# Two-layer token mixer: convolution and recurrent state, then spatially gated MLP

A Trainium2 kernel in Tile, and a series of changes to it. Each change is traced through the code, then its result is given.

The kernel runs 1024 prompt tokens and 64 sample tokens (8 samples of 8) through two layers and a final norm, and keeps activations mostly as `P` by `T` tiles in the 31-slot tag `ft`. Most projections split each operand into a high and a low F32R part and sum three TensorE products per contraction block in PSUM, while ScalarE and VectorE evacuate, activate and split. In layer 0, generators such as `states` and `decode` advance between matmul groups; `decode` computes each sample's recurrent output and its new state `s0`. In layer 1, `pair_units` forms two 128-column blocks from seven products of block sums, `mixed` and `ready` apply the spatial gate, and a last loop over nine token tiles adds the residual and normalises. Recorded dependencies between tiles order the engines, and a tile waits for a slot of its tag at its first write.

## The inputs

The reference program's inputs, by name, type and shape:

~~~text
x_prompt: float32 [1, 1024, 1024]
x_sample: float32 [8, 8, 1024]
state_conv: float32 [1, 8, 30, 1024]
state_hgrn: float32 [1, 8, 8, 128, 128]
norm_ab: float32 [1, 1024]
w_in_ab: float32 [1, 1024, 7168]
conv_w: float32 [1, 31, 1024]
conv_b: float32 [1, 1024]
ln_a_g: float32 [1, 1024]
ln_a_b: float32 [1, 1024]
lb_logits: float32 [2, 1024]
onorm_b: float32 [1, 8, 128]
w_out_ab: float32 [1, 2048, 1024]
norm_c: float32 [1, 1024]
w_in_c: float32 [1, 1024, 6144]
ln_c_g: float32 [1, 2048]
ln_c_b: float32 [1, 2048]
w_s: float32 [1, 8, 128, 128]
b_s: float32 [1, 8, 128]
w_out_c: float32 [1, 2048, 1024]
final_norm: float32 [1024]
~~~

## The kernel

This version passes the check below. Parts that the changes do not touch are left out, as marked.

~~~python
from collections import deque
from contextlib import ExitStack
import concourse.bass as bass
import concourse.tile as tile
from concourse import mybir
from concourse.masks import make_identity
from concourse._compat import with_exitstack
F32 = mybir.dt.float32
F32R = mybir.dt.float32r
I32 = mybir.dt.int32
AF = mybir.ActivationFunctionType
ALU = mybir.AluOpType
P = 128
D = 1024
NPR = 1024
NSB = 8
NSS = 8
NS = NSB * NSS
T = NPR + NS
HT = T // 2
KD = D // P
PIECES = ((0, 368), (368, 352), (720, 368))
FIRST = ((0, 256), (256, 416), (672, 416))
CW = 31
EPS = 1e-6
NFT = 31
AHEAD = 2
LAG = 1
PACE = 1.06
OUT_GAPS = (2, 3, 2, 4, 3, 3, 3, 3)
# ... lines 31 to 39 left out
):
    nc = tc.nc
    cst = ctx.enter_context(tc.tile_pool(name="cst", bufs=1))
    ftp = ctx.enter_context(tc.tile_pool(name="ftp", bufs=NFT))
    wrp = ctx.enter_context(tc.tile_pool(name="wrp", bufs=2))
    whp = ctx.enter_context(tc.tile_pool(name="whp", bufs=3))
    mmp = ctx.enter_context(tc.tile_pool(name="mmp", bufs=4, space=bass.MemoryType.PSUM))
    axp = ctx.enter_context(tc.tile_pool(name="axp", bufs=4, space=bass.MemoryType.PSUM))
    only0 = ExitStack()
    cs0 = only0.enter_context(tc.tile_pool(name="cs0", bufs=1))
    smp = only0.enter_context(tc.tile_pool(name="smp", bufs=2))
    def ft(name, dt=F32, shape=(P, T)):
        return ftp.tile(list(shape), dt, tag="ft", name=name)
    def ta(name, shape, dt=F32):
        return smp.tile(list(shape), dt, tag="a", bufs=5, name=name)
    def tb(name, shape, dt=F32):
        return smp.tile(list(shape), dt, tag="b", bufs=10, name=name)
    def tall(name):
        t = ta(name, [P, 256])
        nc.gpsimd.memset(t[NS:P, :], 0.0)
        return t
    def th(name, shape, dt=F32):
        return smp.tile(list(shape), dt, tag="h", bufs=6, name=name)
    def ps_mm(name):
        return mmp.tile([P, 512], F32, tag="mm", name=name)
    def ps_ax(name):
        return axp.tile([P, 512], F32, tag="ax", name=name)
    def dscr(name, n, w=T, p=P):
        return [tc.dram_tile([p, w], F32, name=f"{name}{i}") for i in range(n)]
# ... lines 69 to 72 left out
    def counted(f):
        def g(**kw):
            n = 1
            for d_ in kw["out"].shape[1:]:
                n *= d_
            clk["dve"] += 0.13 + n / 960
            return f(**kw)
        return g
# ... lines 81 to 92 left out
    def rows(t):
        return P if t < 8 else NS
    ident = cst.tile([P, P], F32, name="ident")
    make_identity(nc, ident)
    epsc = cst.tile([P, 1], F32, name="epsc")
    nc.vector.memset(epsc, EPS)
    warm = cst.tile([P, 1], F32, name="warm")
    act(out=warm, in_=epsc, func=AF.Sqrt)
    w0, w1 = w_in_ab[0], w_in_c[0]
    wo0, wo1 = w_out_ab[0], w_out_c[0]
    def split(hi, lo, src):
        act(out=hi, in_=src, func=AF.Copy)
        tt_op(out=lo, in0=src, in1=hi.bitcast(F32), op=ALU.subtract)
    def wload(spec):
        kind, w2d, rws, c0 = spec
        shape = {"u": [P, 8, P], "h": [P, 4, 256], "q": [P, 2, 512], "qf": [P, 2, 512],
                 "hf": [P, 4, 256]}[kind]
        nk, nc_ = shape[1:]
        raw = wrp.tile(shape, F32, tag="wr", name="wr")
        load(out=raw, in_=w2d[rws * P:(rws + nk) * P, c0:c0 + nc_].rearrange("(k p) c -> p k c", p=P))
        return raw, shape, kind in ("qf", "hf")
    def wsplit(rw):
        raw, shape, roomy = rw
        if not roomy:
            hi = whp.tile(shape, F32R, tag="wh", name="wh")
            lo = whp.tile(shape, F32R, tag="wl", name="wl")
        else:
            hi, lo = ft("fwh", F32R, shape), ft("fwl", F32R, shape)
        split(hi, lo, raw)
        return hi, lo
    VAL, GLU, AGT, QC, FC, IC, BGT = (1024 * i for i in range(7))
    wspecs = []
    def plan_u(w2d, c0):
        wspecs.append(("u", w2d, 0, c0))
    def plan_h(w2d, c0, r0=0, n=2):
        for q in range(n):
            wspecs.append(("h", w2d, r0 + 4 * q, c0))
# ... lines 130 to 157 left out
    def pump():
        if len(wraw) < 2 and wspecs:
            wraw.append((wload(wspecs.popleft()), clk["tick"]))
        if wraw and len(wready) + wuse[0] < 3 and clk["tick"] - wraw[0][1] >= 2:
            wready.append(wsplit(wraw.popleft()[0]))
    def prefetch(n):
        while len(wready) < n and (wraw or wspecs):
            wready.append(wsplit(wraw.popleft()[0] if wraw else wload(wspecs.popleft())))
    def wget(n=1, ahead=None):
        prefetch(n if here["manual"] else n + AHEAD)
        wuse[0] = n
        return [wready.popleft() for _ in range(n)]
# ... lines 170 to 183 left out
    nab = cst.tile([P, 8], F32, name="nab")
    pst = ps_ax("pst")
    nc.tensor.transpose(pst[:, 0:8], gr, ident[0:8, 0:8])
    nc.vector.tensor_copy(out=nab, in_=pst[:, 0:8])
    def rsqrt_cols(dst, src, scale):
        tsc(out=dst, in0=src, scalar1=scale, scalar2=EPS, op0=ALU.mult, op1=ALU.add)
        act(out=dst, in_=dst, func=AF.Sqrt)
        nc.vector.reciprocal(out=dst, in_=dst)
    ss0 = cst.tile([P, 9], F32, name="ss0")
# ... lines 193 to 197 left out
    def squares(grp):
        for t in grp:
            n = rows(t)
            sc_ = ss0[0:n, t:t + 1]
            if t % 2 == 1:
                stt(out=junk[0][0:n, 0:D], in0=xt[t][0:n, :], scalar=1.0, in1=xt[t][0:n, :],
                    op0=ALU.mult, op1=ALU.mult, accum_out=sc_)
            else:
                act(out=junk[1][0:n, 0:D], in_=xt[t][0:n, :], func=AF.Square, accum_out=sc_)
# ... lines 207 to 238 left out
    def begun(i, j):
        c0, cn = FIRST[j]
        ps = ps_mm("ps")
        wh, wl = wfirst[i]
        for k in range(KD):
            mm(ps[:, 0:cn], wh[:, k, :], xh[k][:, c0:c0 + cn], start=(k == 0), stop=False)
            mm(ps[:, 0:cn], wh[:, k, :], xl[k][:, c0:c0 + cn], start=False, stop=False)
            mm(ps[:, 0:cn], wl[:, k, :], xh[k][:, c0:c0 + cn], start=False, stop=(k == KD - 1))
        early[i, j] = ps
    def gated_first(i, j):
        c0, cn = FIRST[j]
        act(out=sigs[i][:, c0:c0 + cn], in_=early.pop((i, j))[:, 0:cn], func=AF.Sigmoid)
# ... lines 251 to 278 left out
    oner = cst.tile([P, P], F32R, name="oner")
# ... lines 280 to 283 left out
    def select(t, pattern, base, cm):
        nc.gpsimd.affine_select(out=t, in_=t, pattern=pattern, compare_op=ALU.is_ge,
                                fill=0.0, base=base, channel_multiplier=cm)
# ... lines 287 to 289 left out
    mcaus = cs0.tile([P, P], I32, name="mcaus")
    bmf = cst.tile([NS, NSB], F32, name="bmf")
# ... lines 292 to 294 left out
    bm4 = cs0.tile([96, 4], F32, name="bm4")
# ... lines 296 to 299 left out
    msamp = cs0.tile([NS, NS], I32, name="msamp")
    mblk = cst.tile([NS, NSB], I32, name="mblk")
    scm = cs0.tile([P, 512 + NS], F32, name="scm")
# ... lines 303 to 305 left out
    repl = cst.tile([P, 16, NSS], F32, name="repl")
    sct = []
    for g in range(2):
        t = cs0.tile([P, 4, P], F32, name=f"sct{g}")
        nc.gpsimd.memset(t, 0.0)
        sct.append(t)
    scts = cs0.tile([P, NS], F32, name="scts")
    nc.gpsimd.memset(scts, 0.0)
    wsb = cst.tile([P, NSB, NSS], F32, name="wsb")
# ... lines 315 to 327 left out
    prm = cst.tile([P, nrow], F32, name="prm")
    cwt = cs0.tile([P, CW, KD], F32, name="cwt")
# ... lines 330 to 333 left out
    lbt = cs0.tile([P, 4, KD], F32, name="lbt")
    tail = ft("tail", F32R, (P, KD, P))
    def col(o, i):
        return prm[:, o + i:o + i + 1]
# ... lines 338 to 371 left out
    def lbc(r, h):
        return lbt[:, r, h:h + 1]
    gens, pend = [], deque()
    bg = deque()
    def step():
        for g in list(gens):
            try:
                next(g)
            except StopIteration:
                gens.remove(g)
    def slot(ev, us, steps=True):
        while pend:
            pend.popleft()()
# ... lines 385 to 395 left out
        clk["dve"] = max(clk["dve"], clk["pe"] - 1.0)
    def unit_w(wks, ah, al, evac, pieces=PIECES, every=1):
        n_k = len(wks)
        for j, (c0, cn) in enumerate(pieces):
# ... lines 400 to 408 left out
            else:
                evac(c0, cn, ps[:, 0:cn])
    def unit(ah, al, evac, pieces=PIECES):
        (wh, wl), = wget()
        unit_w([(wh[:, k, :], wl[:, k, :]) for k in range(KD)], ah, al, evac, pieces)
    def tails(ah, al):
        t = ft("tail", F32R, (P, KD, P))
        for k in range(KD):
            nc.vector.tensor_copy(out=t[:, k, 0:NS], in_=ah[k][:, NPR:T].bitcast(F32))
            nc.vector.tensor_copy(out=t[:, k, NS:P], in_=al[k][:, NPR:T].bitcast(F32))
        return t
    def token_unit(ah, al, tail, evac):
        ws = wget(2)
        def w(k):
            return ws[k // 4][0][:, k % 4, :], ws[k // 4][1][:, k % 4, :]
        def done(ev, us):
            if here["manual"]:
                here["pre"] = False
                slot(ev, us)
            else:
                ev()
# ... lines 430 to 446 left out
        def last():
            tl = ta("tl", [NS, 256])
            act(out=tl, in_=ps[NS:P, 0:256], func=AF.Copy)
            tt_op(out=tl, in0=ps[0:NS, 0:256], in1=tl, op=ALU.add)
            return tl
        def tail_out(tl):
            evac(8, NS, tl)
            yield
        if here["manual"]:
            done(lambda: gens.append(tail_out(last())), 1.7)
        else:
            evac(8, NS, last())
    def token_wide(ah, al, tail, evac, tail_first):
        ws = wget(4)
        def w(k):
            return ws[k // 2][0][:, k % 2, :], ws[k // 2][1][:, k % 2, :]
# ... lines 463 to 486 left out
        if not tail_first:
            decode()
    def act_evac(dst, func):
        return lambda a, n, ps: act(out=dst[:, a:a + n], in_=ps, func=func)
    def reload(src, name, dt=F32):
        t = ft(name, dt)
        load(out=t if dt == F32 else t.bitcast(F32), in_=src)
        return t
# ... lines 495 to 499 left out
    SW = CW - 1 + NSS
# ... lines 501 to 503 left out
    gens.append(params())
    def keep(dst, src):
        store(out=dst, in_=src)
        yield
# ... lines 508 to 527 left out
    def u_glu(i):
        if i >= 2:
            sigs[i] = ft("sg")
        for q in range(2):
            st = smp.tile([120, P], F32, tag="st", bufs=4, name="st")
# ... lines 533 to 542 left out
    def u_val(i):
# ... lines 544 to 546 left out
        ab_s = smp.tile([P, NSB, SW], F32, tag="abs", bufs=3, name="abs")
        def pre():
            pst = ps_ax("pst")
            for q in range(2):
                nc.tensor.transpose(pst[:, q * 120:(q + 1) * 120], sts.pop((i, q)), ident[0:120, 0:120])
            nc.vector.memset(ab[:, 0:CW - 1], 0.0)
            yield
            act(out=ab_s[:, :, 0:CW - 1], in_=pst[:, 0:240].rearrange("p (b r) -> p b r", r=CW - 1), func=AF.Copy)
        def evac(a, n, ps):
            pn = min(a + n, NPR) - a
            tt_op(out=ab[:, CW - 1 + a:CW - 1 + a + pn], in0=ps[:, 0:pn], in1=sg[:, a:a + pn], op=ALU.mult)
            if pn < n:
                tt_op(out=ab_s[:, :, CW - 1:], in0=ps[:, pn:n].rearrange("p (b s) -> p b s", s=NSS),
                      in1=sg[:, NPR:T].rearrange("p (b s) -> p b s", s=NSS), op=ALU.mult)
# ... lines 561 to 592 left out
    def chunks(t2):
        return ((t2[:, 0:NPR].rearrange("p (c s) -> p c s", s=64), 32, 16, 0),
                (t2[:, NPR:T].rearrange("p (c s) -> p c s", s=NSS), 4, 8, 16))
    def u_f(h):
        kk = ft("kk")
        hd[h] = {"k2": kk, "done": 0}
        def post():
# ... lines 600 to 612 left out
            sm = smp.tile([P, 4, 24], F32, tag="sm", bufs=4, name="sm")
# ... lines 614 to 625 left out
    def u_i(p):
        vr = {}
        vrows[p] = vr
        def evac(t, n, ps):
            if t == 8:
                vr[8] = tall("vs")
            else:
                if t % 4 == 0:
                    vr["w"] = ft("va", F32, (P, 4, 256))
                vr[t] = vr["w"][:, t % 4, :]
            act(out=vr[t][0:n, :], in_=ps, func=AF.Silu)
        token_unit(xh, xl, tail, evac)
    def u_q(h):
        q2 = ft("q2")
        hd[h]["q2"] = q2
        def evac(a, n, ps):
            tt_op(out=q2[:, a:a + n], in0=ps, in1=hd[h]["e1"][:, a:a + n], op=ALU.mult)
        unit(xh, xl, evac)
        hd[h]["o"] = ft("o")
        gens.extend([states(h, 0), states(h, 1), decode(h)])
    def states(h, g):
# ... lines 647 to 696 left out
        for b in range(4):
            bs = slice(b * P, (b + 1) * P)
            mm(op[:, bs], vr[4 * g + b][:, hs], sct[g][:, b, :], start=True, stop=s_in[b] is None)
            if s_in[b] is not None:
                mm(op[:, bs], s_in[b], q4[:, 2 * b:2 * b + 2, :].rearrange("p c s -> p (c s)"),
                   start=False, stop=True)
        yield
        act(out=o_t[:, g * 512:(g + 1) * 512], in_=op, func=AF.Copy)
        if g == 1:
            store(out=hgrn_prompt[0, 0, h], in_=d["s"])
        d["done"] += 1
    def decode(h):
        d = hd[h]
        k2, q2, sm, o_t = d["k2"], d["q2"], d["sm"], d["o"]
        hs = slice((h % 2) * P, (h % 2) * P + P)
        for _ in range(LAG):
            yield
        s0 = ft("s0", F32, (P, NSB, P))
        load(out=s0, in_=state_hgrn[0, :, h].rearrange("b d v -> d b v"))
        vs = vrows[h // 2][8]
        k3s, q4s = tb("k3s", [P, NS]), tb("q4s", [P, NS])
        for dst, src, r in ((k3s, k2, 1), (q4s, q2, 0)):
            tt_op(out=dst.rearrange("p (b s) -> p b s", s=NSS), in0=src[:, NPR:T].rearrange("p (b s) -> p b s", s=NSS),
                  in1=sm[:, r, 16:24, None].to_broadcast([P, NSB, NSS]), op=ALU.mult)
        sc = ps_ax("sc")
        mm(sc[0:NS, 0:NS], k2[:, NPR:T], q2[:, NPR:T], start=True, stop=True)
        v3s = []
        for q in range(2):
            rs = slice(32 * q, 32 * q + 32)
            v3 = tb("v3", [96, P], F32R)
            act(out=v3[0:32, :], in_=vs[rs, hs], func=AF.Copy)
            act(out=v3[32:64, :], in_=vs[rs, hs], func=AF.Copy)
            v3s.append(v3)
        yield
        vpred(out=scts[0:NS, :], mask=msamp, data=sc[0:NS, 0:NS])
        ks = ta("ks", [P, 2, 3, 32], F32R)
        k3q = k3s.rearrange("p (q r) -> p q r", q=2)
        act(out=ks[:, :, 0, :], in_=k3q, func=AF.Copy)
        act(out=ks[:, :, 2, :], in_=k3q, func=AF.Copy)
        for q in range(2):
            rs = slice(32 * q, 32 * q + 32)
            tt_op(out=v3s[q][64:96, :], in0=vs[rs, hs], in1=v3s[q][rs, :].bitcast(F32), op=ALU.subtract)
        yield
        tt_op(out=ks[:, :, 1, :], in0=k3q, in1=ks[:, :, 0, :].bitcast(F32), op=ALU.subtract)
        ksf = ks.rearrange("p q a r -> p q (a r)").bitcast(F32)
        kp = ps_ax("kp")
        for q in range(2):
            nc.tensor.transpose(kp[0:96, q * P:(q + 1) * P], ksf[:, q, :], ident)
        oi = ps_ax("oi")
        for q in range(2):
            for j in range(4):
                mm(oi[32 * j:32 * j + 32, q * P:(q + 1) * P], q4s[:, 32 * q:32 * q + 32], s0[:, 4 * q + j, :],
                   start=True, stop=True)
        vms = []
        for q in range(2):
            vm = th("vm", [96, 4, P], F32R)
            for b in range(4):
                act(out=vm[:, b, :], in_=v3s[q].bitcast(F32), func=AF.Copy, scale=bm4[:, b:b + 1])
            vms.append(vm)
        yield
        kts = ta("kts", [96, 2, P], F32R)
        act(out=kts.rearrange("p q d -> p (q d)"), in_=kp[0:96, 0:2 * P], func=AF.Copy)
        ot = [tb("ot", [P, P]) for _ in range(2)]
        for q in range(2):
            act(out=ot[q], in_=oi[:, q * P:(q + 1) * P], func=AF.Copy)
        op = ps_ax("op")
        mm(op[:, 0:NS], vs[:, hs], scts, start=True, stop=True)
        dps = [ps_ax("dp0"), ps_ax("dp1")]
        for q in range(2):
            mm(dps[q], kts[:, q, :], vms[q].rearrange("p b v -> p (b v)"), start=True, stop=True)
        for q in range(2):
            nc.tensor.transpose(op[:, NS + 160 * q:NS + 160 * q + P], ot[q], ident)
        yield
        act(out=o_t[:, NPR:T], in_=op[:, 0:NS], func=AF.Copy)
        tt_op(out=o_t[:, NPR:T].rearrange("p (q j s) -> p q j s", q=2, s=NSS),
              in0=op[:, NS:NS + 320].rearrange("p (q j s) -> p q j s", q=2, s=40)[:, :, :, 0:NSS],
              in1=o_t[:, NPR:T].rearrange("p (q j s) -> p q j s", q=2, s=NSS), op=ALU.add)
        for b in range(NSB):
            stt(out=s0[:, b, :], in0=s0[:, b, :], scalar=sm[:, 2, 16 + b:17 + b],
                in1=dps[b // 4][:, (b % 4) * P:(b % 4 + 1) * P], op0=ALU.mult, op1=ALU.add)
        d["done"] += 1
        yield
        store(out=hgrn_sample[0, :, h].rearrange("b d v -> d b v"), in_=s0)
    def u_bg(h):
        gt = ft("gt")
        unit(xh, xl, act_evac(gt, AF.Silu))
        gens.append(norm_b(h, gt))
    def norm_b(h, gt):
        d = hd[h]
        while d["done"] < 3 or not (here["pre"] or h >= 6):
            yield
        o_t = d["o"]
        sq = ft("sq")
        act(out=sq, in_=o_t, func=AF.Square)
        sh = ft("sh", F32R)
        act(out=sh, in_=sq, func=AF.Copy)
# ... lines 793 to 797 left out
        for a, n in PIECES:
            mp = ps_ax("mp")
            mm(mp[:, 0:n], oner, sh[:, a:a + n], start=True, stop=False)
            mm(mp[:, 0:n], oner, sl[:, a:a + n], start=False, stop=True)
            mps.append(mp)
        yield
        for (a, n), mp in zip(PIECES, mps):
            act(out=sq[:, a:a + n], in_=mp[:, 0:n], func=AF.Ln, scale=1.0 / P, bias=epsc)
        yield
        yield
        act(out=sq, in_=sq, func=AF.Exp, scale=-0.5)
        yield
        stt(out=o_t, in0=o_t, scalar=col(o_on, h), in1=sq, op0=ALU.mult, op1=ALU.mult)
        tt_op(out=gt, in0=gt, in1=o_t, op=ALU.mult)
        yield
        bh, bl = ft("bh", F32R), ft("bl", F32R)
# ... lines 814 to 820 left out
    def u_ag(i):
        agt = ft("agt")
        def evac(a, n, ps):
            act(out=agt[:, a:a + n], in_=ps, func=AF.Silu)
            if a + n == T:
                store(out=ag_d[i], in_=agt)
        unit(xh, xl, evac)
# ... lines 828 to 830 left out
    def y_ahead(i, ag=False):
        if i < KD:
            yrs[i] = reload(y_d[i], "yr")
            if ag:
                ags[i] = reload(ag_d[i], "agr")
# ... lines 836 to 872 left out
        def fin(a, n, mp):
            act(out=rs[:, a:a + n], in_=mp[:, 0:n], func=AF.Ln, scale=1.0 / D, bias=epsc)
# ... lines 875 to 902 left out
    def resid_load(m):
        xr = ft("xr", F32, (P, 8, P))
        load(out=xr, in_=xp2[:, m * P:(m + 1) * P].rearrange("(t p) c -> p t c", p=P))
        xrs = smp.tile([P, P], F32, tag="st", bufs=4, name="xrs")
        nc.gpsimd.memset(xrs[NS:P, :], 0.0)
        load(out=xrs[0:NS, :], in_=xs2[:, m * P:(m + 1) * P])
        xrl[m] = xr, xrs
# ... lines 910 to 914 left out
        def turn(t0, n):
            pst = ps_ax("pst")
            for o in range(0, n, P):
                src = xr[:, (t0 + o) // P, :] if n > NS else xrs
                nc.tensor.transpose(pst[:, o:o + P], src, ident)
            psts.append(pst)
        def out(j):
            t0, n = cuts[j]
            act(out=x1[m][:, t0:t0 + n], in_=psts[j][:, 0:n], func=AF.Copy)
# ... lines 924 to 933 left out
    def reload_b(j, to):
        to[0].append(reload(bh_d[j], "oh", F32R))
        to[1].append(reload(bl_d[j], "ol", F32R))
# ... lines 937 to 942 left out
            def reloads():
                for j in range(4):
                    reload_b(j, bhl)
                    if j in (1, 2):
                        yield
# ... lines 948 to 951 left out
    fn = tail = xh = xl = None
    def accum(xs):
        def evac(m):
            xm = xs[m]
            return lambda a, n, ps: tt_op(out=xm[:, a:a + n], in0=ps, in1=xm[:, a:a + n], op=ALU.add)
        return evac
    def out_part(ah, al, evac, ahead=None):
        for mg in range(4):
            (wh, wl), = wget()
            for s in range(2):
                m = 2 * mg + s
                if ahead is not None:
                    ahead(m)
                ms = slice(s * P, (s + 1) * P)
                unit_w([(wh[:, k, ms], wl[:, k, ms]) for k in range(4)], ah, al, evac(m), every=2)
    nxt = {}
    def fetch(ks, hd_, ld_):
        nxt[ks[0]] = ([], [])
        def ahead(m):
            if m < 4:
                nxt[ks[0]][0].append(reload(hd_[ks[m]], "oh", F32R))
                nxt[ks[0]][1].append(reload(ld_[ks[m]], "ol", F32R))
        return ahead
# ... lines 975 to 978 left out
    def ahead_x(m):
        if m >= 4:
            while m not in heads_done:
                step()
            reload_b(m, second)
        if m + 2 < KD:
            resid_load(m + 2)
        if m + 1 < KD:
            gens.append(resid(m + 1))
    def ready(n):
        while len(al) < n:
            step()
        return ah[n - 4:n], al[n - 4:n]
# ... lines 992 to 1010 left out
    sp1 = ctx.enter_context(tc.tile_pool(name="sp1", bufs=2))
    def fu(name, dt=F32, shape=(P, T)):
        return sp1.tile(list(shape), dt, tag="fu", bufs=3, name=name)
    def cx(name, dt=F32):
        return sp1.tile([P, HT], dt, tag="cx", bufs=4, name=name)
    def ta1(name, shape):
        return sp1.tile(list(shape), F32, tag="a", bufs=3, name=name)
    def tb1(name, shape):
        return sp1.tile(list(shape), F32, tag="b", bufs=6, name=name)
    def tw(name, shape):
        return sp1.tile(list(shape), F32, tag="tw", bufs=2, name=name)
# ... lines 1022 to 1025 left out
    def aside(n=1):
        while n and side:
            try:
                next(side[0])
                n -= 1
            except StopIteration:
                side.popleft()
    def normed(j, s2):
        c0, cn = PIECES[j]
        cs = slice(c0, c0 + cn)
        mp = ps_ax("mp")
        mm(mp[:, 0:cn], one1, s2, start=True, stop=True)
        rb = cx("rb")[:, 0:cn]
        act(out=rb, in_=mp[:, 0:cn], func=AF.Sqrt, scale=1.0 / D, bias=epsc)
        nc.vector.reciprocal(out=rb, in_=rb)
        for m in range(KD):
            xn = cx("xn")[:, 0:cn]
            stt(out=xn, in0=x1[m][:, cs], scalar=col(o_nc, m), in1=rb, op0=ALU.mult, op1=ALU.mult)
            act(out=xh[m][:, cs], in_=xn, func=AF.Copy)
            tt_op(out=xl[m][:, cs], in0=xn, in1=xh[m][:, cs].bitcast(F32), op=ALU.subtract)
            yield
    wq = wget(4)
    for j, (c0, cn) in enumerate(PIECES):
        cs = slice(c0, c0 + cn)
        s2 = tw("s2", [P, HT])[:, 0:cn]
        for m in range(KD):
            wh, wl = wq[m // 2]
            ms = slice(m % 2 * P, m % 2 * P + P)
            ps = ps_mm("ps")
            for k in range(4):
                mm(ps[:, 0:cn], wh[:, k, ms], bh[k][:, cs], start=(k == 0), stop=False)
                mm(ps[:, 0:cn], wh[:, k, ms], bl[k][:, cs], start=False, stop=False)
                mm(ps[:, 0:cn], wl[:, k, ms], bh[k][:, cs], start=False, stop=(k == 3))
            tt_op(out=x1[m][:, cs], in0=ps[:, 0:cn], in1=x1[m][:, cs], op=ALU.add)
            store(out=x1_d[m][:, cs], in_=x1[m][:, cs])
            if m == 0:
                act(out=s2, in_=x1[m][:, cs], func=AF.Square)
            else:
                sq = cx("sq")[:, 0:cn]
                act(out=sq, in_=x1[m][:, cs], func=AF.Square)
                tt_op(out=s2, in0=s2, in1=sq, op=ALU.add)
            aside()
        side.append(normed(j, s2))
    bh = bl = wq = wh = wl = None
    v_d = [dscr(f"v{g}_d", 4, 1024) for g in range(4)]
    vs_d = dscr("vs_d", 4, 512, NS)
    bst = cst.tile([P, 9, 4, 6], F32, name="bst")
    LO, HI = slice(0, HT), slice(HT, T)
    sums_h, sums_l = {}, {}
    diff = [ft("diff", F32, (P, 2, HT)) for _ in range(2)]
    def halves(i):
        def part(nm, k, cs):
            t = cx(nm)
            tt_op(out=t, in0=xh[k][:, cs].bitcast(F32), in1=xl[k][:, cs].bitcast(F32), op=ALU.add)
            return t
        def parted(r, t):
            if i % 2 == 0:
                sums_h[r, i // 2], sums_l[r, i // 2] = ft("sh", F32R, (P, 2, HT)), ft("sl", F32R, (P, 2, HT))
            h, l = sums_h[r, i // 2][:, i % 2, :], sums_l[r, i // 2][:, i % 2, :]
            act(out=h, in_=t, func=AF.Copy)
            tt_op(out=l, in0=t, in1=h.bitcast(F32), op=ALU.subtract)
        a21, s = part("a21", i, HI), part("a22", i + 4, HI)
        yield
        tt_op(out=s, in0=s, in1=a21, op=ALU.subtract)
        parted(1, s)
        yield
        a11 = part("a11", i, LO)
        tt_op(out=diff[i // 2][:, i % 2, :], in0=a11, in1=a21, op=ALU.subtract)
        yield
        stt(out=s, in0=s, scalar=-1.0, in1=a11, op0=ALU.mult, op1=ALU.subtract)
        parted(2, s)
        yield
        a12 = part("a12", i + 4, LO)
        stt(out=s, in0=s, scalar=-1.0, in1=a12, op0=ALU.mult, op1=ALU.subtract)
        parted(3, s)
        yield
    def s_load(c0):
        ks = []
        for q in range(2):
            raw = wrp.tile([P, 4, 256], F32, tag="wr", name="wr")
            load(out=raw, in_=w1[q * 512:(q + 1) * 512, c0:c0 + 256].rearrange("(k p) c -> p k c", p=P))
            ks.append(raw)
        return ks
    def s_prep(ks, ops):
        b11, b12 = ks[0][:, :, 0:P], ks[0][:, :, P:256]
        b21, b22 = ks[1][:, :, 0:P], ks[1][:, :, P:256]
        t41, t23 = tw("t41", [P, 2, 4, P]), tw("t23", [P, 2, 4, P])
        tt_op(out=t41[:, 1], in0=b11, in1=b12, op=ALU.add)
        tt_op(out=t23[:, 0], in0=t41[:, 1], in1=b22, op=ALU.add)
        tt_op(out=t23[:, 1], in0=b22, in1=b12, op=ALU.add)
        tt_op(out=t41[:, 0], in0=t23[:, 0], in1=b21, op=ALU.add)
        for two in ((b11, t23[:, 0]), (b21, t23[:, 1]), (t41,), (b22,)):
            wh = whp.tile([P, 2, 4, P], F32R, tag="wh", name="wh")
            wl = whp.tile([P, 2, 4, P], F32R, tag="wl", name="wl")
            if two[0] is t41:
                split(wh, wl, t41)
            else:
                for e, src in enumerate(two):
                    split(wh[:, e], wl[:, e], src)
            ops.extend((wh[:, e], wl[:, e]) for e in range(1 if two[0] is b22 else 2))
            yield
    pairs = [c for h in range(8) for c in (256 * h, 4096 + 256 * h)]
    sraw = []
    for g in range(4):
        vq = {}
        def evac(t, n, ps):
            if t == 8:
                dst = cx("vs")[0:NS, 0:512]
            else:
                if t % 2 == 0:
                    vq["w"] = tw("vq", [P, 2, 512])
                dst = vq["w"][:, t % 2, :]
            act(out=dst, in_=ps, func=AF.Gelu_apprx_tanh)
            nc.vector.bn_stats(out=bst[0:n, t, g, :], in_=dst)
            if t == 8:
                store(out=vs_d[g], in_=dst)
            elif t % 2 == 1:
                store(out=v_d[g][t // 2], in_=vq["w"].rearrange("p a b -> p (a b)"))
            aside(3 if g == 0 else 1)
            if g == 0 and t == 4:
                tl1.append(tails(xh, xl))
            if t == 4 and g in (1, 2):
                side.append(halves(g - 1))
            if t == 0 and g == 3:
                side.extend([halves(2), halves(3)])
            if t == 2 and g == 3:
                sraw.append(s_load(pairs[0]))
        if g == 0:
# ... lines 1154 to 1157 left out
    for i in range(4):
        act(out=xh[i][:, HI], in_=diff[i // 2][:, i % 2, :], func=AF.Copy)
        tt_op(out=xl[i][:, HI], in0=diff[i // 2][:, i % 2, :], in1=xh[i][:, HI].bitcast(F32), op=ALU.subtract)
    diff = None
    mv = cst.tile([P, 9, 2], F32, name="mv")
    for t in range(9):
        nc.vector.bn_aggr(out=mv[0:rows(t), t, :], in_=bst[0:rows(t), t, :, :])
    rv = cst.tile([P, 9], F32, name="rv")
    nm = cst.tile([P, 9], F32, name="nm")
    for n, ts in ((P, slice(0, 8)), (NS, slice(8, 9))):
        rsqrt_cols(rv[0:n, ts], mv[0:n, ts, 1], 1.0)
        stt(out=nm[0:n, ts], in0=mv[0:n, ts, 0], scalar=-1.0, in1=rv[0:n, ts], op0=ALU.mult, op1=ALU.mult)
    yh_d = dscr("yh_d", 16)
    yl_d = dscr("yl_d", 16)
    gvs = gmlp_v_sample[0].rearrange("b s d -> (b s) d")
    def head_load(h):
        c0 = h * 256
        wst = sp1.tile([P, P], F32, tag="st", bufs=4, name="wst")
        load(out=wst, in_=w_s[0, h])
        bsb = sp1.tile([P, P], F32, tag="st", bufs=4, name="bsb")
# ... lines 1178 to 1187 left out
        gb = [sp1.tile([P, 256], F32, tag="gb", name="gb") for _ in range(2)]
# ... lines 1189 to 1191 left out
    def prepare(h, wst, bsb, va, vb, vs, gb):
        c0 = h * 256
        pst = ps_ax("pst")
        nc.tensor.transpose(pst[:, 0:P], wst, ident)
        wsT = tb1("wsT", [P, P])
        act(out=wsT, in_=pst[:, 0:P], func=AF.Copy)
        select(wsT, [[1, P]], 0, -1)
        vr = [va[:, t, :] for t in range(4)] + [vb[:, t, :] for t in range(4)] + [vs]
        for t in range(9):
            n = rows(t)
            act(out=vr[t][0:n, :], in_=vr[t][0:n, :], func=AF.Identity, scale=rv[0:n, t:t + 1], bias=nm[0:n, t:t + 1])
        for t, dst in ((7, gmlp_v_prompt[0, 0]), (8, gvs)):
            n = rows(t)
            vo = ta1("vo", [P, 256])
            tt_op(out=vo[0:n, :], in0=vr[t][0:n, :], in1=gb[0][0:n, :], op=ALU.mult)
            tt_op(out=vo[0:n, :], in0=vo[0:n, :], in1=gb[1][0:n, :], op=ALU.add)
            store(out=dst[:, c0:c0 + 256], in_=vo[0:n, :])
        yield
        pst = ps_ax("pst")
        mm(pst[:, 0:P], one1, wsT, start=True, stop=True)
        mm(pst[:, P:P + NSS], repl.rearrange("p b s -> p (b s)"), wsT[:, 0:NSS], start=True, stop=True)
        cb = []
        for d in range(2):
            c_t = tb1("cb", [P, P])
            stt(out=c_t, in0=pst[:, 0:P], scalar=col(o_lcb, 2 * h + d), in1=bsb, op0=ALU.mult, op1=ALU.add)
            cb.append(c_t)
        ws8 = sp1.tile([NS, NSS], F32, tag="ws8", name="ws8")
        nc.vector.tensor_copy(out=ws8, in_=pst[0:NS, P:P + NSS])
        nc.vector.copy_predicated(out=wsb[0:NS], mask=mblk[:, :, None].to_broadcast([NS, NSB, NSS]),
                                  data=ws8[:, None, :].to_broadcast([NS, NSB, NSS]))
        yield wsT, cb, vr
    def mixed(h, d, u, wsT, cb, vr):
        ds_ = slice(d * P, (d + 1) * P)
        gc = col(o_lcg, 2 * h + d)
        for g in range(2):
            mp = ps_ax("mp")
            for b in range(4):
                mm(mp[:, b * P:(b + 1) * P], vr[4 * g + b][:, ds_], wsT, start=True, stop=True)
            mx = cx("mx")
            stt(out=mx[:, 0:512].rearrange("p (b t) -> p b t", b=4),
                in0=mp.rearrange("p (b t) -> p b t", b=4), scalar=gc,
                in1=cb[d][:, None, :].to_broadcast([P, 4, P]), op0=ALU.mult, op1=ALU.add)
            us = u[:, g * 512:(g + 1) * 512]
            tt_op(out=us, in0=us, in1=mx[:, 0:512], op=ALU.mult)
        mp = ps_ax("mp")
        mm(mp[:, 0:NS], vr[8][:, ds_], wsb.rearrange("p b s -> p (b s)"), start=True, stop=True)
        mx = cx("mx")
        stt(out=mx[:, 0:NS].rearrange("p (b s) -> p b s", s=NSS),
            in0=mp[:, 0:NS].rearrange("p (b s) -> p b s", s=NSS), scalar=gc,
            in1=cb[d][:, None, 0:NSS].to_broadcast([P, NSB, NSS]), op0=ALU.mult, op1=ALU.add)
        tt_op(out=u[:, NPR:T], in0=u[:, NPR:T], in1=mx[:, 0:NS], op=ALU.mult)
    def a_(k0, cs):
        return [(xh[k][:, cs], xl[k][:, cs]) for k in range(k0, k0 + 4)]
    def s_(r):
        return [(sums_h[r, i // 2][:, i % 2, :], sums_l[r, i // 2][:, i % 2, :]) for i in range(4)]
    def pair_units(ops, d0, d1, func, after, ready):
        xs = (a_(0, LO), s_(2), a_(4, LO), a_(0, HI), a_(4, HI), s_(1), s_(3))
        for n, xk in enumerate(xs):
            while len(ops) <= n:
                after(-1)
            wh, wl = ops[n]
            for j in range(2):
                ps = ps_mm("ps")[:, 0:HT // 2]
                lo = slice(j * (HT // 2), (j + 1) * (HT // 2))
                hi = slice(HT + lo.start, HT + lo.stop)
                for k, (xhk, xlk) in enumerate(xk):
                    mm(ps, wh[:, k], xhk[:, lo], start=(k == 0), stop=False)
                    mm(ps, wh[:, k], xlk[:, lo], start=False, stop=False)
                    mm(ps, wl[:, k], xhk[:, lo], start=False, stop=(k == 3))
                if n == 0:
                    act(out=d0[:, hi], in_=ps, func=AF.Copy)
                for dst, src in (((), ((d1[:, lo], d0[:, hi]),), ((d0[:, lo], d0[:, hi]),), ((d1[:, hi], d1[:, lo]),),
                                  ((d0[:, hi], d1[:, hi]),), ((d1[:, hi], d1[:, hi]), (d1[:, lo], d1[:, lo])),
                                  ((d1[:, lo], d1[:, lo]),))[n]):
                    tt_op(out=dst, in0=ps, in1=src, op=ALU.add)
            if n in (2, 4, 5, 6):
                d, cs = {2: (0, LO), 4: (0, HI), 5: (1, HI), 6: (1, LO)}[n]
                dst = (d0, d1)[d][:, cs]
                act(out=dst, in_=dst, func=func, scale=-1.0 if d else 1.0)
                ready(d, cs)
            after(n)
    def turn_on(gen):
        if gen is not None:
            next(gen, None)
    x2 = []
    hl = {0: head_load(0)}
    nops = []
    cur = s_prep(sraw.pop(), nops)
    for _ in range(3):
        next(cur)
    first = PARTS1[0]
    for h in range(8):
        u = [ft("u") for _ in range(2)]
        prep = prepare(h, *hl.pop(h))
        got = []
        for half, func in enumerate((AF.Gelu_apprx_tanh, AF.Silu)):
            n_pair = 2 * h + half
            ops, nops = nops, []
            state = {"raw": None, "gen": None}
            def after(n, nops=nops, state=state, half=half, h=h, n_pair=n_pair):
                if n in (-1, 1):
                    turn_on(cur)
                if n == 1 and n_pair + 1 < len(pairs):
                    state["raw"] = s_load(pairs[n_pair + 1])
                if n == 3 and state["raw"] is not None:
                    state["gen"] = s_prep(state["raw"], nops)
                if n in (3, 5, 6):
                    turn_on(state["gen"])
                if half == 0:
                    if n == 0:
                        next(prep)
                    elif n == 2:
                        got.append(next(prep))
                elif n in (0, 2):
                    mixed(h, n // 2, u[n // 2], *got[0])
                    if n == 2 and h < 7:
                        hl[h + 1] = head_load(h + 1)
            def ready(d, cs, h=h, u=u):
                if half == 0:
                    return
                k = 2 * h + d
                tt_op(out=g_t[d][:, cs], in0=g_t[d][:, cs], in1=u[d][:, cs], op=ALU.mult)
                hi = cx("yh", F32R)
                act(out=hi, in_=g_t[d][:, cs], func=AF.Copy)
                store(out=yh_d[k][:, cs], in_=hi.bitcast(F32))
                lo = g_t[d][:, cs].bitcast(F32R)
                tt_op(out=lo, in0=g_t[d][:, cs], in1=hi.bitcast(F32), op=ALU.subtract)
                store(out=yl_d[k][:, cs], in_=g_t[d][:, cs])
            if half == 0:
                pair_units(ops, *u, func, after, ready)
            else:
                g_t = [ft("g"), ft("g")]
                pair_units(ops, *g_t, func, after, ready)
            cur = state["gen"]
    xh = xl = u = g_t = prep = sums_h = sums_l = None
    x2 = [reload(x1_d[m], f"x2_{m}") for m in range(2)]
    for ks in PARTS1[:3]:
        for mg in range(4):
            wspecs.append(("h", wo1, ks[0], mg * 256))
    nxt[0] = ([], [])
    for k in first:
        nxt[0][0].append(reload(yh_d[k], "oh", F32R))
        nxt[0][1].append(reload(yl_d[k], "ol", F32R))
    def ahead0(m):
        if m + 2 < KD:
            x2.append(reload(x1_d[m + 2], f"x2_{m + 2}"))
        f1(m)
    f1 = fetch(PARTS1[1], yh_d, yl_d)
    out_part(*nxt.pop(0), accum(x2), ahead0)
    for q in (1, 2):
        out_part(*nxt.pop(PARTS1[q][0]), accum(x2), fetch(PARTS1[q + 1], yh_d, yl_d))
    ah, al = nxt.pop(PARTS1[3][0])
    fg = ft("fg", F32, (P, D))
    load(out=fg, in_=final_norm[None, :].to_broadcast([P, D]))
    fw = [[wsplit(wload(("qf", wo1, PARTS1[3][0] + 2 * q, 512 * c))) for q in range(2)] for c in range(2)]
    ss3 = cst.tile([P, 9, 3], F32, name="ss3")
    for t in range(9):
        n = rows(t)
        ts = slice(t * P, t * P + n)
        xo = ft("xo", F32, (P, D))
        for c in range(2):
            pst = ps_ax("pst")
            for m in range(4):
                nc.tensor.transpose(pst[0:n, m * P:(m + 1) * P], x2[4 * c + m][:, ts], ident)
            act(out=xo[0:n, 512 * c:512 * c + 512], in_=pst[0:n, :], func=AF.Copy)
        junk = ft("junk", F32, (P, D))
        for c in range(2):
            gs = slice(512 * c, 512 * c + 512)
            ps = ps_mm("ps")
            for k in range(4):
                wh, wl = (w[:, k % 2, :] for w in fw[c][k // 2])
                mm(ps[0:n, :], ah[k][:, ts], wh, start=(k == 0), stop=False)
                mm(ps[0:n, :], ah[k][:, ts], wl, start=False, stop=False)
                mm(ps[0:n, :], al[k][:, ts], wh, start=False, stop=(k == 3))
            tt_op(out=xo[0:n, gs], in0=ps[0:n, :], in1=xo[0:n, gs], op=ALU.add)
            act(out=junk[0:n, gs], in_=xo[0:n, gs], func=AF.Square, accum_out=ss3[0:n, t, c:c + 1])
            tt_op(out=xo[0:n, gs], in0=xo[0:n, gs], in1=fg[0:n, gs], op=ALU.mult)
            if c == 0:
                tsc(out=ss3[0:n, t, 0:1], in0=ss3[0:n, t, 0:1], scalar1=1.0 / D, scalar2=EPS, op0=ALU.mult, op1=ALU.add)
        r3 = ss3[0:n, t, 2:3]
        act(out=r3, in_=ss3[0:n, t, 1:2], func=AF.Sqrt, scale=1.0 / D, bias=ss3[0:n, t, 0:1])
        nc.vector.reciprocal(out=r3, in_=r3)
        act(out=xo[0:n, 0:512], in_=xo[0:n, 0:512], func=AF.Copy, scale=r3)
        tsc(out=xo[0:n, 512:D], in0=xo[0:n, 512:D], scalar1=r3, scalar2=None, op0=ALU.mult)
        store(out=yp2[ts, :] if t < 8 else ys2, in_=xo[0:n, :])
_INS = ['x_prompt', 'x_sample', 'state_conv', 'state_hgrn', 'norm_ab', 'w_in_ab', 'conv_w', 'conv_b',
        'ln_a_g', 'ln_a_b', 'lb_logits', 'onorm_b', 'w_out_ab', 'norm_c', 'w_in_c', 'ln_c_g', 'ln_c_b',
        'w_s', 'b_s', 'w_out_c', 'final_norm']
_OUTS = [((1, 1024, 1024), 'float32'), ((8, 8, 1024), 'float32'), ((1, 1, 30, 1024), 'float32'),
         ((1, 1, 8, 128, 128), 'float32'), ((1, 1, 128, 2048), 'float32'), ((1, 8, 30, 1024), 'float32'),
         ((1, 8, 8, 128, 128), 'float32'), ((1, 8, 8, 2048), 'float32')]
def kernel(**inputs):
# ... lines 1384 to 1390 left out
    for name in _INS:
        a = _np.ascontiguousarray(inputs[name])
        arrays[f"in_{name}_dram"] = a
        args.append(nc.dram_tensor(f"in_{name}_dram", a.shape, _mybir.dt.from_np(a.dtype), kind="ExternalInput").ap())
    for i, (shape, dtype) in enumerate(_OUTS):
        dt = _mybir.dt.from_np(_np.dtype(dtype))
        args.append(nc.dram_tensor(f"out_{i}_dram", shape, dt, kind="ExternalOutput").ap())
    with _tile.TileContext(nc) as tc:
        kernel_body(tc, *args)
    r = _run(nc, [arrays], core_ids=[0])
    got = tuple(r.results[0][f"out_{i}_dram"] for i in range(len(_OUTS)))
    return got
~~~

## The check

Each version is built for the chip and then run in the instruction-level simulator with its race detector on. The run must end, and the outputs must be finite and agree with the reference within bounds. A version can fail by a data race (a PSUM bank conflict among them), a semaphore race, a deadlock, NaN or inf, wrong values, a read of memory that it has not written, or a refusal by the build. The simulator fills memory that was never written with NaN and refuses most reads of bytes that still belong to an earlier tile. Tile gives a tile its slot at its first write; tiles of one tag take their slots in the order in which the code first writes them, while other ready work may be reordered; a deadlock over slots is found when the kernel is built.

## Change 1, to the kernel above

~~~diff
--- before.py
+++ after.py
@@ -742,11 +742,6 @@
         kp = ps_ax("kp")
         for q in range(2):
             nc.tensor.transpose(kp[0:96, q * P:(q + 1) * P], ksf[:, q, :], ident)
-        oi = ps_ax("oi")
-        for q in range(2):
-            for j in range(4):
-                mm(oi[32 * j:32 * j + 32, q * P:(q + 1) * P], q4s[:, 32 * q:32 * q + 32], s0[:, 4 * q + j, :],
-                   start=True, stop=True)
         vms = []
         for q in range(2):
             vm = th("vm", [96, 4, P], F32R)
@@ -756,21 +751,15 @@
         yield
         kts = ta("kts", [96, 2, P], F32R)
         act(out=kts.rearrange("p q d -> p (q d)"), in_=kp[0:96, 0:2 * P], func=AF.Copy)
-        ot = [tb("ot", [P, P]) for _ in range(2)]
-        for q in range(2):
-            act(out=ot[q], in_=oi[:, q * P:(q + 1) * P], func=AF.Copy)
         op = ps_ax("op")
-        mm(op[:, 0:NS], vs[:, hs], scts, start=True, stop=True)
+        mm(op[:, 0:NS], vs[:, hs], scts, start=True, stop=False)
+        for b in range(NSB):
+            mm(op[:, b * NSS:(b + 1) * NSS], s0[:, b, :], q4s[:, b * NSS:(b + 1) * NSS], start=False, stop=(b == NSB - 1))
         dps = [ps_ax("dp0"), ps_ax("dp1")]
         for q in range(2):
             mm(dps[q], kts[:, q, :], vms[q].rearrange("p b v -> p (b v)"), start=True, stop=True)
-        for q in range(2):
-            nc.tensor.transpose(op[:, NS + 160 * q:NS + 160 * q + P], ot[q], ident)
         yield
         act(out=o_t[:, NPR:T], in_=op[:, 0:NS], func=AF.Copy)
-        tt_op(out=o_t[:, NPR:T].rearrange("p (q j s) -> p q j s", q=2, s=NSS),
-              in0=op[:, NS:NS + 320].rearrange("p (q j s) -> p q j s", q=2, s=40)[:, :, :, 0:NSS],
-              in1=o_t[:, NPR:T].rearrange("p (q j s) -> p q j s", q=2, s=NSS), op=ALU.add)
         for b in range(NSB):
             stt(out=s0[:, b, :], in0=s0[:, b, :], scalar=sm[:, 2, 16 + b:17 + b],
                 in1=dps[b // 4][:, (b % 4) * P:(b % 4 + 1) * P], op0=ALU.mult, op1=ALU.add)
~~~

The change drops the `oi`/`ot` path of `decode` and adds each sample's `s0`–`q4s` product straight into `op[:, 0:NS]`, inside the accumulation group that the `vs`–`scts` matmul opens. Two things are to be checked: whether each eight-column matmul with `start=False` adds onto the sum already in its own columns of `op`, and whether those matmuls read `s0` before `stt` overwrites it.

`mm(op[:, 0:NS], vs[:, hs], scts, start=True, stop=False)` writes 64 columns on all 128 partitions of `op`, a `[P, 512]` F32 tile that fills one 2 KiB bank. The eight added matmuls write columns `b * NSS` to `b * NSS + 7` for b = 0 to 7, which are exactly those 64. The Trainium skill's page "PSUM — Partial Sum Buffer" states that the opening flag clears the bank's written bits, that the write sets them on its own columns, and that a matmul without the flag adds where the bit is set. `dp0` and `dp1` open in other banks, because `op` is still unread. Each `s0[:, b, :]` against eight columns of `q4s` gives 128 value rows by 8 tokens, so sample b receives its state term once, and `act(out=o_t[:, NPR:T], in_=op[:, 0:NS], func=AF.Copy)` reads the full sum.

Matmul b reads `s0[:, b, :]` before the `yield`. `stt(out=s0[:, b, :], ...)` stands after it in the code, so the recorded read-then-write dependency holds the update back. Every product uses the loaded state.

Verdict: it passes the check.

Result: the version passed the check.

## Change 2, on top of change 1

~~~diff
--- before.py
+++ after.py
@@ -1333,8 +1333,12 @@
     fg = ft("fg", F32, (P, D))
     load(out=fg, in_=final_norm[None, :].to_broadcast([P, D]))
     fw = [[wsplit(wload(("qf", wo1, PARTS1[3][0] + 2 * q, 512 * c))) for q in range(2)] for c in range(2)]
-    ss3 = cst.tile([P, 9, 3], F32, name="ss3")
-    for t in range(9):
+    ss3 = cst.tile([P, 9, 4], F32, name="ss3")
+    td = ft("td", F32R, (P, 4, P))
+    for k in range(4):
+        vcopy(out=td[:, k, 0:NS], in_=ah[k][:, NPR:T].bitcast(F32))
+        vcopy(out=td[:, k, NS:P], in_=al[k][:, NPR:T].bitcast(F32))
+    for t in (8, 0, 1, 2, 3, 4, 5, 6, 7):
         n = rows(t)
         ts = slice(t * P, t * P + n)
         xo = ft("xo", F32, (P, D))
@@ -1344,21 +1348,39 @@
                 nc.tensor.transpose(pst[0:n, m * P:(m + 1) * P], x2[4 * c + m][:, ts], ident)
             act(out=xo[0:n, 512 * c:512 * c + 512], in_=pst[0:n, :], func=AF.Copy)
         junk = ft("junk", F32, (P, D))
-        for c in range(2):
-            gs = slice(512 * c, 512 * c + 512)
+        cuts = ((0, 512), (512, 512)) if t != 7 else ((0, 512), (512, 256), (768, 256))
+        for e, (c0, cn) in enumerate(cuts):
+            gs = slice(c0, c0 + cn)
             ps = ps_mm("ps")
+            def w(k):
+                return (x_[:, k % 2, c0 % 512:c0 % 512 + cn] for x_ in fw[c0 // 512][k // 2])
             for k in range(4):
-                wh, wl = (w[:, k % 2, :] for w in fw[c][k // 2])
-                mm(ps[0:n, :], ah[k][:, ts], wh, start=(k == 0), stop=False)
-                mm(ps[0:n, :], ah[k][:, ts], wl, start=False, stop=False)
-                mm(ps[0:n, :], al[k][:, ts], wh, start=False, stop=(k == 3))
-            tt_op(out=xo[0:n, gs], in0=ps[0:n, :], in1=xo[0:n, gs], op=ALU.add)
-            act(out=junk[0:n, gs], in_=xo[0:n, gs], func=AF.Square, accum_out=ss3[0:n, t, c:c + 1])
+                wh, wl = w(k)
+                if t < 8:
+                    mm(ps[0:n, 0:cn], ah[k][:, ts], wh, start=(k == 0), stop=False)
+                    mm(ps[0:n, 0:cn], ah[k][:, ts], wl, start=False, stop=False)
+                    mm(ps[0:n, 0:cn], al[k][:, ts], wh, start=False, stop=(k == 3))
+                else:
+                    if k > 0:
+                        mm(ps[0:NS, :], td[:, k - 1, 0:NS], wb, start=False, stop=False)
+                    if k == 3:
+                        mm(ps[0:NS, :], td[:, k, 0:NS], wl, start=False, stop=False)
+                    mm(ps, td[:, k, :], wh, start=(k == 0), stop=(k == 3))
+                    wb = wl
+            if t == 8:
+                tl = cx("tl")[0:NS, 0:512]
+                act(out=tl, in_=ps[NS:P, :], func=AF.Copy)
+                tt_op(out=xo[0:n, gs], in0=tl, in1=xo[0:n, gs], op=ALU.add)
+            tt_op(out=xo[0:n, gs], in0=ps[0:n, 0:cn], in1=xo[0:n, gs], op=ALU.add)
+            act(out=junk[0:n, gs], in_=xo[0:n, gs], func=AF.Square, accum_out=ss3[0:n, t, e:e + 1])
             tt_op(out=xo[0:n, gs], in0=xo[0:n, gs], in1=fg[0:n, gs], op=ALU.mult)
-            if c == 0:
+            if e == 0:
                 tsc(out=ss3[0:n, t, 0:1], in0=ss3[0:n, t, 0:1], scalar1=1.0 / D, scalar2=EPS, op0=ALU.mult, op1=ALU.add)
-        r3 = ss3[0:n, t, 2:3]
-        act(out=r3, in_=ss3[0:n, t, 1:2], func=AF.Sqrt, scale=1.0 / D, bias=ss3[0:n, t, 0:1])
+            elif e + 1 < len(cuts):
+                stt(out=ss3[0:n, t, 0:1], in0=ss3[0:n, t, 1:2], scalar=1.0 / D, in1=ss3[0:n, t, 0:1],
+                    op0=ALU.mult, op1=ALU.add)
+        r3 = ss3[0:n, t, 3:4]
+        act(out=r3, in_=ss3[0:n, t, e:e + 1], func=AF.Sqrt, scale=1.0 / D, bias=ss3[0:n, t, 0:1])
         nc.vector.reciprocal(out=r3, in_=r3)
         act(out=xo[0:n, 0:512], in_=xo[0:n, 0:512], func=AF.Copy, scale=r3)
         tsc(out=xo[0:n, 512:D], in0=xo[0:n, 512:D], scalar1=r3, scalar2=None, op0=ALU.mult)
~~~

The change processes token tile 8 first in the final loop, through the packed operand `td`, cuts the last tile's columns in three, and widens `ss3`. Two things are to be checked: whether the matmuls for `t == 8` leave every high and low product exactly once in the two halves of `ps`, and whether `td` and the `xo` and `junk` tiles all get `ft` slots.

For `t == 8`, `td[:, k, :]` holds 64 high columns and 64 low columns. `mm(ps, td[:, k, :], wh, ...)` therefore puts high times `wh` in rows 0 to 63 and low times `wh` in rows 64 to 127, for four k. `wb` carries the previous `wl`: k = 1, 2, 3 add high times `wl` of blocks 0, 1, 2, and k = 3 adds block 3 before the closing matmul. The only `start=True` is the first matmul, over all rows and columns. The two `tt_op` adds then fold `tl` and `ps[0:n, 0:cn]` into `xo`, so each product enters once.

Live `ft` tiles are `x2` 8, `ah` and `al` 8, `fg` 1, `fwh` and `fwl` 8, and `td` 1: 26 of 31. Five slots remain for `xo` and `junk`, two per pass, freed by the store and the last Square. The 2048 bytes of `td` fit a 4352-byte slot.

In `ss3`, tile 7 adds columns 0 and 1 before `e` = 2; the other tiles end at `e` = 1. `r3` has column 3 to itself.

Verdict: it passes the check.

Result: the version passed the check.

## Change 3, to the kernel above

~~~diff
--- before.py
+++ after.py
@@ -1245,8 +1245,9 @@
     def s_(r):
         return [(sums_h[r, i // 2][:, i % 2, :], sums_l[r, i // 2][:, i % 2, :]) for i in range(4)]
     def pair_units(ops, d0, d1, func, after, ready):
-        xs = (a_(0, LO), s_(2), a_(4, LO), a_(0, HI), a_(4, HI), s_(1), s_(3))
-        for n, xk in enumerate(xs):
+        xs = (a_(0, LO), s_(2), a_(4, LO), a_(0, HI), s_(1), a_(4, HI), s_(3))
+        acc = {}
+        for n, (xk, key) in enumerate(zip(xs, "XYXYZYZ")):
             while len(ops) <= n:
                 after(-1)
             wh, wl = ops[n]
~~~

The change swaps the fifth and sixth entries of `xs` in `pair_units`, adds an empty dict `acc`, and zips `xs` with a string of keys. Two things are to be checked: whether the zip with `"XYXYZYZ"` still yields all seven products with `xk` unpacked as before, and whether each entry of `xs` meets the weight operand in `ops[n]` and the destinations listed for that `n`.

The string `"XYXYZYZ"` has seven characters and `xs` has seven entries, so `zip` drops none. `(xk, key)` unpacks each pair, and neither `key` nor `acc` is used afterwards. All seven products are formed.

`s_prep` appends operands in the order `b11`, `t23[:, 0]`, `b21`, `t23[:, 1]`, `t41[:, 0]`, `t41[:, 1]`, `b22`. Here `t41[:, 0]` is b11+b12+b22+b21 and `t41[:, 1]` is b11+b12. The destination list is still indexed by `n`: n = 4 makes `d0[:, hi]`, and n = 5 adds to `d1[:, hi]` and `d1[:, lo]`. `halves` builds `s_(1)` as a22 - a21, and `a_(4, HI)` is a22.

With the old order, n = 4 gave a22·(b11+b12+b22+b21), and `d0[:, hi]` summed to a21·b11 + a22·b21. Now n = 4 multiplies a22 - a21 by that sum, which leaves `d0[:, hi]` short by a21·(b11+b12+b22+b21). Likewise n = 5 multiplies a22 by b11+b12, so both halves of `d1` carry an extra a21·(b11+b12). Only `d0[:, lo]` is right; the wrong `u` and `g_t` feed `yh_d`, `yl_d` and the final outputs.

Verdict: it gives wrong values.

Result: the version gave wrong values.

~~~text
output 0 (1, 1024, 1024): relative error 1.342e-01 (under 2e-2 is asked for); farthest at (0, 750, 159): -0.9490247368812561 for 1.9314210414886475
output 1 (8, 8, 1024): relative error 1.112e-01 (under 2e-2 is asked for); farthest at (0, 0, 936): -1.0164272785186768 for 0.8207279443740845
output 2 (1, 1, 30, 1024): relative error 2.017e-06 (under 2e-2 is asked for); farthest at (0, 0, 19, 697): 7.570627212524414 for 7.570671558380127
output 3 (1, 1, 8, 128, 128): relative error 6.059e-06 (under 2e-2 is asked for); farthest at (0, 0, 0, 74, 85): 5.944162368774414 for 5.944272994995117
output 4 (1, 1, 128, 2048): relative error 6.604e-06 (under 2e-2 is asked for); farthest at (0, 0, 19, 1415): 9.026961326599121 for 9.027168273925781
[cut]
~~~
